# A change to a kernel

A Trainium2 kernel in raw Bass. Each change is traced through the code before it is run; then its result is given, and at the end why.

## The inputs

From the reference program:

~~~python
D_MODEL = 1024
BATCH = 1
SEQ = 512
DEPTH = 2
GRID_W = 64
CTX_LEN = 256
N_MIXERS = 2
N_LAYERS_A = (DEPTH + N_MIXERS - 1) // N_MIXERS
N_LAYERS_B = DEPTH // N_MIXERS
N_MOD = 6
NORM_EPS = 1e-6
CHUNK = 128
GMLP_WIDTH = 2 * D_MODEL
GMLP_GROUP_CH = 128
GMLP_GROUPS = GMLP_WIDTH // GMLP_GROUP_CH
LN_EPS = 1e-5
RWKV_HEAD = 64
RWKV_HEADS = D_MODEL // RWKV_HEAD
DECAY_LORA = 64
AAA_LORA = 64
GATE_LORA = 160
GN_EPS = 64e-5
N_DIR = 2
N_GROUPS = 4
EXPERTS_PER_GROUP = 8
N_EXPERTS = N_GROUPS * EXPERTS_PER_GROUP
EXPERT_HIDDEN = 512
TOP_K = 2
MOE_BLOCK = 128
HEAD_DIM = 64
BLOCK = 128
A_HEADS = 8
A_KV_HEADS = 2
A_WINDOW = 128
B_HEADS = 8
B_CONFIGS = ((128, 1), (512, 4), (2048, 16))
NUM_BUCKETS = 32
MAX_DISTANCE = 2048
C_HEADS = 16
C_Q_RANK = 256
C_KV_RANK = 128
C_NOPE = 64
C_ROPE = 32
C_V = 64
ROPE_THETA = 10000.0
EPS = 1e-6
A_WIDTH = A_HEADS * HEAD_DIM
A_KV_WIDTH = A_KV_HEADS * HEAD_DIM
B_WIDTH = B_HEADS * HEAD_DIM
AB_WIDTH = A_WIDTH + B_WIDTH
def setup_inputs(seed=0):
    out = dict(first_inputs(seed))
    for name, value in second_inputs(seed + 1).items():
        if name != "x":
            out[name + "_2"] = value
    return out
def setup_inputs(seed=0):
    import zlib
    import numpy as np
    out = dict(_drawn_inputs(seed))
    spreads = {}
    factors = {'ga_b_in': 4.689,
     'ga_ln_g': 3.171,
     'ga_ln_b': 8.0,
     'ga_b_out': 4.057,
     'rw_w1': 6.46,
     'rw_w2': 7.443,
     'rw_a1': 2.755,
     'rw_k_k': 2.849,
     'rw_ln_g': 2.81,
     'rw_ln_b': 8.0,
     'moe_b_grp': 4.407,
     'moe_b_exp': 7.235,
     'norm_w_2': 8.0,
     'ab_sinks_2': 8.0,
     'c_q_norm_2': 8.0,
     'c_kv_norm_2': 8.0,
     'final_norm_2': 2.817}
    for name, (base, spread) in spreads.items():
        noise = np.random.default_rng([zlib.crc32(name.encode()), seed]).standard_normal(out[name].shape)
        drawn = base * np.exp(spread * noise) if base else spread * noise
        out[name] = jnp.asarray(drawn.astype(out[name].dtype))
    for name, factor in factors.items():
        out[name] = (out[name] * factor).astype(out[name].dtype)
    return out
~~~

## The kernel

This version passes the check below. Parts that the changes do not touch are left out, as marked.

~~~python
from contextlib import ExitStack, contextmanager
import numpy as np
import concourse.bass as bass
from concourse import mybir
P = 128
F32 = mybir.dt.float32
I32 = mybir.dt.int32
U32 = mybir.dt.uint32
ALU = mybir.AluOpType
ACT = mybir.ActivationFunctionType
AX = mybir.AxisListType.X
D = 1024
KD = D // P
T = 512
TC = 256
NT = T // P
NTA = (T + TC) // P
TA = T + TC
# ... lines 19 to 24 left out
def signals(nc, names, soft=None):
    soft = soft or {}
    with ExitStack() as held:
        sems = [soft[n] if n in soft else held.enter_context(nc.semaphore(n)) for n in names.split()]
# ... lines 29 to 32 left out
            def _(sp):
                for s in hard:
                    sp.sem_clear(s)
            if len(hard) < len(sems):
                @block.gpsimd
                def _(pool):
                    pool.dma_reset()
                    for n in names.split():
                        if n in soft:
                            pool.sem_clear(soft[n])
# ... lines 43 to 53 left out
    return bass.AP(tensor=ap.tensor, offset=ap.offset + offset, ap=[[0, parts], [1, n]])
def side_by_side(parts):
    where, cols, at = {}, [], 0
# ... lines 57 to 63 left out
    return side_by_side({"ident": i == j, "before": i < j, "ones": np.ones((P, P)), "iota": np.tile(np.arange(32), (P, 1))})
def scan_constants():
    i, j = np.meshgrid(np.arange(P), np.arange(P), indexing="ij")
    at, to = np.meshgrid(np.arange(P) % CHUNK, np.arange(CHUNK), indexing="ij")
# ... lines 68 to 70 left out
        "scan_keep": np.tile((np.arange(TA) % CHUNK != 0), (P, 1)),
# ... lines 72 to 81 left out
CHUNK = 64
# ... lines 83 to 86 left out
SCAN_WHERE, SCAN_CONST = scan_constants()
# ... lines 88 to 90 left out
        sb = lambda name, shape, dt=F32: held.enter_context(nc.sbuf_tensor(name, shape, dt))
        self.x = sb("x_tokens", [P, NTA, D])
        self.const = sb("const_cols", [P, CONST.shape[1]])
        self.ps = held.enter_context(nc.psum_tensor("banks", [P, 8, HALF], F32))
# ... lines 95 to 98 left out
    def c(self, name, parts=P):
        at, n = WHERE[name]
        return self.const[0:parts, at:at + n]
# ... lines 102 to 106 left out
            def _(sp):
                sp.dma_start(core.x[:, 0:NT, :], ins["x"].rearrange("a (t p) d -> p (a t) d", p=P)).then_inc(loaded, 16)
                sp.dma_start(core.x[:, NT:NTA, :], ins["ctx"].rearrange("a (t p) d -> p (a t) d", p=P)).then_inc(loaded, 16)
                sp.dma_start(core.const[:, :], ins["const"]).then_inc(loaded, 16)
                sp.wait_ge(loaded, 48)
# ... lines 112 to 117 left out
        sb = lambda name, shape, dt=F32: held.enter_context(nc.sbuf_tensor(name, shape, dt))
# ... lines 119 to 124 left out
        c_in, silu_done, c_turned, c_ready, cleared, bias_in, w0, w1, w2, w_used, product, taken, chain_s, scaled, stored = sems
# ... lines 126 to 199 left out
def norm_turn(core, tiles, gains, shifts, eps, hT, keep=None, then_load=None):
# ... lines 201 to 208 left out
        sb = lambda name, shape, dt=F32: held.enter_context(nc.sbuf_tensor(f"{name}_{tag}", shape, dt))
        spread = sb("spread_rows", [P, len(srcs), D])
# ... lines 211 to 215 left out
        spread_in, squared, rooted, rstd_ready, scaled, h_ready, turned, moved_low, moved_high, kept0, kept1, chain_s, act_s = sems
# ... lines 217 to 219 left out
            def _(sp):
                for k, (ap, at) in enumerate(srcs):
                    sp.dma_start(spread[:, k, :], rows(ap, at, D)).then_inc(spread_in, 16)
                if then_load is not None:
                    sp.wait_ge(h_ready, n)
                    then_load(sp)
                if keep is not None:
                    sp.wait_ge(kept[0], 16 * ((n + 1) // 2))
                    sp.wait_ge(kept[1], 16 * (n // 2))
# ... lines 229 to 294 left out
def gmlp(core, hT):
# ... lines 296 to 302 left out
    with ExitStack() as held:
        sb = lambda name, shape, dt=F32: held.enter_context(nc.sbuf_tensor(name, shape, dt))
# ... lines 305 to 346 left out
            def _(pool):
                with nc.allow_non_contiguous_dma(reason="2048 bias values, one by one"):
                    pool.dma_start(b_u[:, :], ins["ga_b_in"][0, 0:W].rearrange("(k p) -> p k", p=P)).then_inc(cols_in, 16)
# ... lines 350 to 439 left out
        with nc.Block() as block:
# ... lines 441 to 453 left out
            def _(dve):
                chain = Chain(dve, chain_s)
# ... lines 456 to 495 left out
E = 32
# ... lines 497 to 501 left out
def moe(core, layer, nt):
# ... lines 503 to 505 left out
    with ExitStack() as held:
        sb = lambda name, shape, dt=F32: held.enter_context(nc.sbuf_tensor(f"{name}_{layer}", shape, dt))
# ... lines 508 to 514 left out
        index = sb("cell_index", [P, nb, 2], I32)
# ... lines 516 to 537 left out
        sb = lambda name, shape, dt=F32: held.enter_context(nc.sbuf_tensor(f"{name}_{layer}", shape, dt))
# ... lines 539 to 589 left out
            def _(act):
                act.wait_ge(shifted, 1)
                act.activation(grp[:, 3, :, :], grp[:, 0, :, :], ACT.Exp).then_inc(exp_done, 1)
                act.wait_ge(second, 1)
                act.activation(m[:, 7, :], m[:, 6, :], ACT.Exp).then_inc(exp2_done, 1)
# ... lines 595 to 661 left out
            def _(pool):
                pool.wait_ge(cells_set, 16)
                pool.wait_ge(entry_in, 16)
                pool.wait_ge(cells_ready, 1)
                for c in range(2):
                    for t in range(nt):
                        pool.indirect_dma_start(cells, bass.IndirectOffsetOnAxis(ap=cell[:, c, t:t + 1], axis=0),
                                                entry[:, c, t, :], None).then_inc(scattered, 16)
                pool.wait_ge(scattered, 16 * 2 * nt)
def experts(core, layer, nb, h_rows, y_rows, index, wg, wu, wd, gate_src, up_src, down_src, gate_in, up_in, down_in):
    nc = core.nc
    ps = core.ps
    X_LOW, X_HIGH, G, U, H, Y = 0, 1, 2, 3, 4, 5
    with ExitStack() as held:
        sb = lambda name, shape, dt=F32: held.enter_context(nc.sbuf_tensor(f"{name}_{layer}", shape, dt))
# ... lines 677 to 698 left out
            def _(sp):
                with sp.Fori(0, E // 2 - 1) as i:
                    for r in range(2):
                        sp.wait_ge(g_sum, 2 * i + (r + 1))
                        sp.dma_start(wg[:, r, :, :], gate_src[bass.ds(2 * i + (r + 2), 1)].rearrange("a p k f -> p (a k) f")).then_inc(gate_in[r], 16)
                        sp.wait_ge(u_sum, 2 * i + (r + 1))
                        sp.dma_start(wu[:, r, :, :], up_src[bass.ds(2 * i + (r + 2), 1)].rearrange("a p k f -> p (a k) f")).then_inc(up_in[r], 16)
                        sp.wait_ge(y_sum, 2 * i + (r + 1))
                        sp.dma_start(wd[:, r, :, :], down_src[bass.ds(2 * i + (r + 2), 1)].rearrange("a p k f -> p (a k) f")).then_inc(down_in[r], 16)
# ... lines 708 to 818 left out
    nc, ps = core.nc, core.ps
    with ExitStack() as held:
        sb = lambda name, shape, dt=F32: held.enter_context(nc.sbuf_tensor(f"{name}_b{layer}", shape, dt))
# ... lines 822 to 836 left out
                        def _(sp):
                            e = sp.value_load(beyond[0:1, bass.ds(b + 1, 1)], min_val=0, max_val=E - 1)
                            sp.dma_start(wg[:, 0, :, :], gate_src[bass.ds(e, 1)].rearrange("a p k f -> p (a k) f")).then_inc(w_in, 16)
                            sp.dma_start(wu[:, 0, :, :], up_src[bass.ds(e, 1)].rearrange("a p k f -> p (a k) f")).then_inc(w_in, 16)
                            sp.dma_start(wd[:, 0, :, :], down_src[bass.ds(e, 1)].rearrange("a p k f -> p (a k) f")).then_inc(w_in, 16)
                        @block.gpsimd
                        def _(pool):
                            pool.tensor_copy(lanes[:, :], index[:, bass.ds(b + E, 1), :].rearrange("p a c -> p (a c)")).then_inc(lanes_set, 1)
                            pool.wait_ge(lanes_set, 1)
                            pool.indirect_dma_start(xs[:, :], None, h_rows, bass.IndirectOffsetOnAxis(ap=lanes[:, 0:1].bitcast(U32), axis=0)).then_inc(x_in, 16)
                            pool.wait_ge(y_ready, 2)
                            pool.indirect_dma_start(y_rows, bass.IndirectOffsetOnAxis(ap=lanes[:, 1:2].bitcast(U32), axis=0), ys[:, :], None).then_inc(y_out, 16)
                            pool.wait_ge(y_out, 16)
# ... lines 850 to 871 left out
                        def _(act):
                            act.wait_ge(gu_sum, 1)
                            act.activation(sg[:, :], ps[:, 2, :], ACT.Silu).then_inc(silu_done, 1)
# ... lines 875 to 890 left out
        sb = lambda name, shape, dt=F32: held.enter_context(nc.sbuf_tensor(f"{name}_{layer}", shape, dt))
# ... lines 892 to 898 left out
            def _(sp):
                for st in range(2):
                    ap, at = mod_row(core, layer, st, 5)
                    sp.dma_start(gt[:, st, :], rows(ap, at, D)).then_inc(gate_rows_in, 16)
                for t in range(nt):
                    if t >= 2:
                        sp.wait_ge(y_added, t - 1)
                    sp.dma_start(y[:, t % 2, :, :], y_rows[0:2 * tl, :].rearrange("(c t p) d -> t p c d", c=2, p=P)[t]).then_inc(y_in[t % 2], 16)
# ... lines 907 to 917 left out
DIRS = 2
# ... lines 919 to 922 left out
CHUNKS = TA // CHUNK
LEVELS = 6
PARAMS = ("mu0", "mu1", "mu2", "mu3", "mu4", "mu5", "w0_0", "w0_1", "a0_0", "a0_1", "k_k", "k_a", "r_k", "one_less_k_a")
SQRT_E = float(np.exp(-0.5))
# ... lines 927 to 940 left out
def run(steps):
    for _ in steps:
        pass
def rwkv(core, layer):
    nc, ins = core.nc, core.ins
    with ExitStack() as held:
        sb = lambda name, shape, dt=F32: held.enter_context(nc.sbuf_tensor(name, shape, dt))
        dram = lambda name, shape: nc.dram_tensor(name, shape, F32, kind="Internal").ap()
        r_dram, k_dram = dram("r_channels", [KD, P, TA]), dram("k_channels", [KD, P, TA])
        v_dram, y_dram = dram("v_rows", [TA, D]), dram("y_rows_rwkv", [T, D])
        x_parked = dram("x_parked", [T, D])
        params = sb("channel_params", [P, len(PARAMS), KD])
# ... lines 953 to 963 left out
def projections(core, hT, params, tw, ta, tg, tg2, r_dram, k_dram, v_dram, x_parked):
    nc, ins = core.nc, core.ins
    ps = core.ps
    HT2 = TA // 2
    with ExitStack() as held:
        sb = lambda name, shape, dt=F32: held.enter_context(nc.sbuf_tensor(name, shape, dt))
# ... lines 970 to 977 left out
        params_in, small_in, w_in0, w_in1, xx_ready, mix_ready, lora_sum, lora_done, product, moved, st0, st1, st2, st3, chain_s, x_stored = s
# ... lines 979 to 984 left out
        with nc.Block() as block:
            @block.gpsimd
            def _(pool):
                with nc.allow_non_contiguous_dma(reason="vectors laid out by channel on partitions"):
                    col = lambda ap: ap.rearrange("a (k p) -> p a k", p=P)
# ... lines 990 to 1091 left out
def recurrence(core, params, tw, ta, bonus, r_dram, k_dram, v_dram, y_dram):
    nc, ins = core.nc, core.ins
    with ExitStack() as held:
        sb = lambda name, shape, dt=F32: held.enter_context(nc.sbuf_tensor(name, shape, dt))
        con = sb("scan_masks", [P, SCAN_CONST.shape[1]])
        sets = [{
            "AR": sb(f"a_and_r{q}", [P, DIRS, NTA, 2, P]),
            "B": sb(f"b_scaled{q}", [P, DIRS, TA]), "K": sb(f"k_scaled{q}", [P, DIRS, TA]),
            "V": sb(f"v_tokens_two_heads{q}", [P, NTA, P]),
            "E": sb(f"exp_whole{q}", [P, DIRS, CHUNKS]),
# ... lines 1102 to 1107 left out
        c_ = lambda name, n=1: con[:, SCAN_WHERE[name][0]:SCAN_WHERE[name][0] + n * SCAN_WHERE[name][1]]
# ... lines 1109 to 1111 left out
                def _(sp):
                    sp.dma_start(con[:, :], ins["scan_const"]).then_inc(const_in, 16)
                    sp.wait_ge(const_in, 16)
# ... lines 1115 to 1117 left out
        prepare = Prepare(core, held, c_, params, tw, ta, bonus, r_dram, k_dram, v_dram)
        def two_heads(c, q, nxt, prev):
            if nxt is not None:
                prepare.begin(nxt, sets[1 - q])
            scan = Scan(core, prev, outs[1 - q], state, y_tokens, y_dram) if prev is not None else None
            chunks(core, c_, {**sets[q], "kept": outs[q]}, scratch, scan, prepare if nxt is not None else None)
# ... lines 1124 to 1146 stand in the diff
        self.c, self.to = c, to
    def use(self, sems):
        self.s = dict(zip(self.SIGNALS.split(), sems))
    def alone(self):
        with signals(self.core.nc, self.SIGNALS) as sems:
            self.use(sems)
            with self.core.nc.Block() as block:
                @block.sync
                def _(sp):
                    self.load(sp)
                @block.tensor
                def _(pe):
                    run(self.on_tensor(pe))
                @block.scalar
                def _(act):
                    run(self.on_scalar(act))
# ... lines 1163 to 1174 stand in the diff
        s, ps, H2 = self.s, self.core.ps, TA // 2
        pe.wait_ge(s["lora_in"], 32)
        for n, (w, src) in enumerate(((self.w2, self.tw), (self.a2, self.ta))):
            for z in range(DIRS):
                part = slice(z * LORA, (z + 1) * LORA)
                if n or z:
                    pe.wait_ge(s["sig_done"], 2 * (2 * n + z))
                for half in range(2):
                    pe.matmul(ps[:, 2 + 4 * half, 0:H2], w[part, :], src[part, half * H2:(half + 1) * H2], start=True, stop=True).then_inc(s["lora_sum"], 1)
# ... lines 1184 to 1192 stand in the diff
            last = pe.matmul(ps[:, 7, 2 * t:2 * t + 2], self.kk2[:, t * P:(t + 1) * P], self.c_("head_pick"), start=True, stop=True)
        last.then_inc(s["bonus_sum"], 1)
# ... lines 1195 to 1201 stand in the diff
                    act.wait_ge(s["lora_sum"], 4 * n + 2 * z + half + 1)
# ... lines 1203 to 1306 stand in the diff
    ORDER = [CTX + LAT, CTX[::-1] + LAT[::-1]]
    NC = len(CTX)
    ROW = [slice(0, 64), slice(64, 128)]
    def __init__(self, core, c, b, S, y_tokens, y_dram):
        self.core, self.c, self.b, self.S, self.y_tokens, self.y_dram = core, c, b, S, y_tokens, y_dram
    def use(self, sems):
        self.s = dict(zip(self.SIGNALS.split(), sems))
    def alone(self):
        with signals(self.core.nc, self.SIGNALS) as sems:
# ... lines 1316 to 1318 left out
                def _(sp):
                    self.store(sp)
                @block.tensor
                def _(pe):
                    run(self.on_tensor(pe))
                @block.scalar
                def _(act):
                    self.on_scalar(act)
                @block.vector
                def _(dve):
                    run(self.on_vector(dve))
    def store(self, sp):
        sp.wait_ge(self.s["y_moved"], 1)
        sp.dma_start(self.y_dram.rearrange("(t p) d -> p t d", p=P)[:, :, bass.ds(self.c * P, P)], self.y_tokens[:, :, :]).then_inc(self.s["y_stored"], 16)
        sp.wait_ge(self.s["y_stored"], 16)
    def on_tensor(self, pe):
        s, ps, b, S, NC, row = self.s, self.core.ps, self.b, self.S, self.NC, self.ROW
        for j in range(CHUNKS):
            if j:
                pe.wait_ge(s["state"], DIRS * j)
# ... lines 1339 to 1346 left out
            if j >= NC:
                if j > NC:
                    pe.wait_ge(s["y_added"], DIRS * (j - NC))
# ... lines 1350 to 1360 left out
    def on_vector(self, dve):
        s, ps, b, S, NC = self.s, self.core.ps, self.b, self.S, self.NC
        dve.memset(S[:, :, :, :], 0.0).then_inc(s["state_set"], 1)
        for j in range(CHUNKS):
# ... lines 1365 to 1368 left out
                    dve.scalar_tensor_tensor(S[:, z, (j + 1) % 2, :], ps[:, 3, z * CHUNK:(z + 1) * CHUNK], b["E"][:, z, ch:ch + 1], b["G"][:, z, ch, :],
                                             ALU.mult, ALU.add).then_inc(s["state"], 1)
            if j >= NC:
                dve.wait_ge(s["read"], j - NC + 1)
                if j > NC:
                    dve.wait_ge(s["y_added"], DIRS * (j - NC))
# ... lines 1375 to 1379 left out
    def on_scalar(self, act):
        act.wait_ge(self.s["y_turned"], 1)
        act.activation(self.y_tokens[:, :, :].rearrange("p t c -> p (t c)"), self.core.ps[:, 3, :], ACT.Copy).then_inc(self.s["y_moved"], 1)
def chunk_scratch(sb):
    two = lambda name, shape: [sb(f"{name}{h}", shape) for h in range(2)]
    LR, MR = two("l_and_rb", [P, 4, 2, CHUNK]), two("m_and_rk", [P, 4, 2, CHUNK])
# ... lines 1386 to 1391 left out
def chunks(core, c_, b, scratch, scan, prepare):
    nc, ps = core.nc, core.ps
    PAIRS = [(4, 5), (0, 1), (2, 3)]
    out = b["kept"]
    with ExitStack() as held:
# ... lines 1397 to 1404 left out
        s = held.enter_context(signals(nc, "products by_dve by_act by_pool dve_chain pool_chain" + (" " + Scan.SIGNALS if scan else "")
                                       + (" " + Prepare.SIGNALS if prepare else "")))
        products, by_dve, by_act, by_pool, chain_s, pool_s = s[:6]
        rest = 6
        if scan:
            rest += len(Scan.SIGNALS.split())
            scan.use(s[6:rest])
# ... lines 1412 to 1417 stand in the diff
        by_dir = lambda ap: ap.rearrange("p (z t) c -> p z t c", z=DIRS)
        both = lambda name, n, w: c_(name, n).rearrange("p (z c) -> p z c", z=DIRS)[:, :, 0:w].unsqueeze(2).to_broadcast([P, DIRS, 2, w])
        fours = lambda ap, w=CHUNK: ap.rearrange("p (u c) -> p u c", c=w)
        with nc.Block() as block:
            @block.sync
            def _(sp):
                if prepare:
                    prepare.load(sp)
                if scan:
                    scan.store(sp)
            @block.tensor
            def _(pe):
                ahead = prepare.on_tensor(pe) if prepare else nothing
                behind = scan.on_tensor(pe) if scan else nothing
                for rnd, pair in enumerate(PAIRS):
# ... lines 1433 to 1436 left out
                    wait = lambda sem, order, name, back=0: pe.wait_ge(sem, order.of(name, rnd - back)) if rnd >= back else None
                    ar = 2 if lat else 1
# ... lines 1439 to 1470 left out
                    for n in lv:
# ... lines 1472 to 1482 left out
                        for h in range(2):
# ... lines 1484 to 1487 left out
                                        pe.matmul(ps[row[cc], 4 * h, u * CHUNK:(u + 1) * CHUNK], XX[h][row[cc], 1, u, :], Z[h][row[cc], u, :], start=True, stop=True)
                            for u in range(4):
                                for cc in range(2):
# ... lines 1491 to 1497 stand in the diff
                            next(ahead, None)
                    if rnd == 2 and prepare:
                        if scan:
                            pe.wait_ge(scan.s["y_added"], DIRS * 2 * NT)
# ... lines 1502 to 1508 stand in the diff
                    for h in range(2):
                        wait(by_dve, DVE, f"XX{LEVELS - 1}_{h}")
# ... lines 1511 to 1548 left out
                run(ahead)
                run(behind)
            @block.vector
            def _(dve):
                do = Chain(dve, chain_s)
# ... lines 1554 to 1559 stand in the diff
                    for h in range(2):
                        dve.wait_ge(products, PE.of("P1", rnd))
                        DVE.mark(dve.tensor_tensor(by_dir(LR[h][:, :, :, :].rearrange("p u a c -> p u (a c)")[:, :, 0:wide]),
                                                   by_dir(fours(ps[:, 4 * h, :], P)[:, :, 0:wide]), both("lt0", 4, wide), ALU.mult), by_dve, f"LR_{h}")
                    for h in range(2):
                        dve.wait_ge(products, PE.of("XA", rnd))
                        DVE.mark(dve.tensor_tensor(by_dir(XX[h][:, 0, :, :]), by_dir(fours(ps[:, 4 * h + 1, 0:4 * CHUNK])), both("x0", 2, CHUNK), ALU.mult),
                                 by_dve, f"XA_{h}")
                    for h in range(2):
                        dve.wait_ge(products, PE.of("P2", rnd))
                        DVE.mark(dve.tensor_tensor(by_dir(MR[h][:, :, :, :].rearrange("p u a c -> p u (a c)")[:, :, 0:wide]),
                                                   by_dir(fours(ps[:, 4 * h + 2, :], P)[:, :, 0:wide]), both("lt0", 4, wide), ALU.mult), by_dve, f"MR_{h}")
                    for n in lv:
                        for h in range(2):
                            dve.wait_ge(products, PE.of(f"XX{n}_{h}", rnd))
# ... lines 1575 to 1584 stand in the diff
                            for z in range(DIRS):
                                at = out["Q"][:, z, pair[0] * P:(pair[1] + 1) * P].rearrange("p (t a c) -> p t a c", a=2, c=CHUNK)[:, :, cc, :]
                                dve.tensor_tensor(at, fours(ps[:, 4 * cc, 2 * z * CHUNK:(2 * z + 2) * CHUNK]),
                                                  b["AR"][:, z, pair[0]:pair[1] + 1, 1, inner[cc]], ALU.add)
                        at = slice(2 * pair[0] + cc, 2 * pair[1] + cc + 1, 2)
# ... lines 1590 to 1593 left out
                    dve.wait_ge(products, PE.of("F", rnd))
# ... lines 1595 to 1603 left out
            def _(act):
                copy = lambda dst, src: act.activation(dst, src, ACT.Copy)
                ahead = prepare.on_scalar(act) if prepare else nothing
                for rnd, pair in enumerate(PAIRS):
                    need = lambda name: act.wait_ge(products, PE.of(name, rnd))
# ... lines 1609 to 1616 left out
                        ACTS.mark(copy(AM[h][:, :, 1, :], fours(ps[:, 4 * h + 2, 0:4 * CHUNK])), by_act, f"MV_{h}")
                    for n in lv:
# ... lines 1619 to 1632 stand in the diff
                    need("YC")
                    if pair[0] < NT:
                        for cc in range(2):
                            at = out["Y"][:, pair[0] * P:(pair[1] + 1) * P].rearrange("p (t a c) -> p t a c", a=2, c=CHUNK)[:, :, cc, :]
                            last = copy(at, fours(ps[:, 4 * cc + 1, 0:2 * CHUNK]))
                        ACTS.mark(last, by_act, "YC")
# ... lines 1639 to 1650 stand in the diff
                    for h in range(2):
                        L = by_dir(LR[h][:, :, 0, :])
                        pool.wait_ge(by_dve, DVE.of(f"LR_{h}", rnd))
                        POOL.mark(pool.tensor_tensor(by_dir(LQ[h][:, 1, :, :]), L, quarters(1), ALU.mult), by_pool, f"LQ1_{h}")
                        do(pool.tensor_tensor(by_dir(XX[h][:, 1, :, :]), L, quarters(0), ALU.mult))
                        pool.wait_ge(by_dve, DVE.of(f"XA_{h}", rnd))
                        xx = XX[h][:, :, :, :].rearrange("p a u c -> p (a u) c")
                        POOL.mark(pool.tensor_tensor(xx, xx, ident, ALU.add), by_pool, f"XX0_{h}")
                    for n in lv[1:]:
                        for h in range(2):
# ... lines 1661 to 1666 stand in the diff
    with ExitStack() as held:
        sb = lambda name, shape, dt=F32: held.enter_context(nc.sbuf_tensor(name, shape, dt))
# ... lines 1669 to 1671 left out
        spread = sb("head_gain_bias", [P, 3, D])
# ... lines 1673 to 1681 left out
        with nc.Block() as block:
            @block.sync
            def _(sp):
                for n, (ap, at) in enumerate(((ins["rw_ln_g"], 0), (ins["rw_ln_b"], 0), mod_row(core, layer, 0, 2))):
                    sp.dma_start(spread[:, n, :], rows(ap, at, D)).then_inc(small_in, 16)
# ... lines 1687 to 1778 left out
A_HEADS, B_HEADS, C_HEADS = 8, 8, 16
# ... lines 1780 to 1804 left out
def norm_in_place(core, gain, dst=None):
# ... lines 1806 to 1808 left out
        sb = lambda name, shape, dt=F32: held.enter_context(nc.sbuf_tensor(f"{name}_{tag}", shape, dt))
# ... lines 1810 to 1816 left out
            def _(sp):
                sp.dma_start(g[:, :], rows(*gain, D)).then_inc(gain_in, 16)
                if dst is not None:
                    for t in range(NT):
                        sp.wait_ge(x_ready, t + 1)
                        sp.dma_start(dst[t * P:(t + 1) * P, :], core.x[:, t, :]).then_inc(stored, 16)
                    sp.wait_ge(stored, 16 * NT)
            @block.scalar
            def _(act):
                do = Chain(act, act_s)
                for t in range(NT):
                    do(act.activation(junk[:, :], core.x[:, t, :], ACT.Square, accum_out=ss[:, t:t + 1]))
                act.sem_inc(squared, 1)
                act.wait_ge(rooted, 1)
                act.activation(ss[:, :], ss[:, :], ACT.Sqrt).then_inc(root_ready, 1)
# ... lines 1832 to 1842 left out
def attention(core, tag, units, w, w_out, w_in):
    nc, ps = core.nc, core.ps
    n = len(units)
    with ExitStack() as held:
        sb = lambda name, shape, dt=F32: held.enter_context(nc.sbuf_tensor(f"{name}_{tag}", shape, dt))
# ... lines 1848 to 1854 left out
        with nc.Block() as block:
            @block.sync
            def _(sp):
                sp.dma_start(w[:, :, :], w_out.rearrange("(k p) n -> p k n", p=P)).then_inc(w_in, 16)
# ... lines 1859 to 1884 left out
            def _(dve):
                do = Chain(dve, chain_s)
                for i in range(n + 4):
                    if i < n:
                        _, _, bias, scale, _, sink, _ = units[i]
# ... lines 1890 to 1925 left out
    nc, ps = core.nc, core.ps
    with ExitStack() as held:
        sb = lambda name, shape, dt=F32: held.enter_context(nc.sbuf_tensor(f"{name}_{tag}", shape, dt))
# ... lines 1929 to 1956 left out
            def _(act):
                for t in range(NT):
                    if t >= 2:
                        act.wait_ge(out_sum, 2 * (t - 1))
                    act.wait_ge(turned, 2 * t + 2)
                    act.activation(oT[:, t % 2, 4:8, :].rearrange("p k c -> p (k c)"), ps[:, 1, :], ACT.Copy).then_inc(high, 1)
# ... lines 1963 to 1983 left out
def window_layer(core):
    nc, ins, ps = core.nc, core.ins, core.ps
    with ExitStack() as held:
        sb = lambda name, shape, dt=F32: held.enter_context(nc.sbuf_tensor(name, shape, dt))
# ... lines 1988 to 1991 left out
        bias = sb("bias_tables", [P, 2, A_HEADS, T])
# ... lines 1993 to 2015 left out
    nc, ins, ps = core.nc, core.ins, core.ps
    with ExitStack() as held:
        sb = lambda name, shape, dt=F32: held.enter_context(nc.sbuf_tensor(name, shape, dt))
# ... lines 2019 to 2056 left out
            def _(sp):
                for n, parts in enumerate(LOADS):
                    if n >= RING:
                        sp.wait_ge(product, last_of(n - RING))
                    for c0, cols, at in parts:
                        sp.dma_start(ring[:, n % RING, :, at:at + cols], w[:, :, c0:c0 + cols]).then_inc(w_in[n % RING], 16)
# ... lines 2063 to 2097 left out
            def _(act):
                for i, (n, kind, at, cols, dst) in enumerate(SUMS):
                    act.wait_ge(product, i + 1)
                    src = ps[:, i % BANKS, :] if kind == "ch" else ps[:, i % BANKS, 0:cols]
                    act.activation(dst, src, ACT.Silu if n >= 5 else ACT.Copy).then_inc(moved, 1)
            @block.vector
            def _(dve):
                for j in range(4):
                    n = SPAN // 2
                    dve.wait_ge(e_sum, j + 1)
                    dve.tensor_copy(by_dist[:, j // 2, (j % 2) * n:(j % 2 + 1) * n], ps[0:A_HEADS, 6 + j % 2, 0:n]).then_inc(e_moved, 1)
                for g in range(TABLES):
                    dve.wait_ge(table_sum, g + 1)
                    dve.tensor_copy(bias[:, g // A_HEADS, g % A_HEADS, :], ps[:, 6 + g % 2, :]).then_inc(table_ready, 1)
def latent_layer(core):
    nc, ins, ps = core.nc, core.ins, core.ps
    with ExitStack() as held:
        sb = lambda name, shape, dt=F32: held.enter_context(nc.sbuf_tensor(name, shape, dt))
# ... lines 2116 to 2132 left out
def latent_inputs(core, hT, qT, kT, v, z, con):
    nc, ins, ps = core.nc, core.ins, core.ps
    HF = ROPE // 2
    with ExitStack() as held:
        sb = lambda name, shape, dt=F32: held.enter_context(nc.sbuf_tensor(name, shape, dt))
# ... lines 2138 to 2158 left out
        with nc.Block() as block:
            @block.gpsimd
            def _(pool):
                with nc.allow_non_contiguous_dma(reason="512 positions, by token on partitions"):
                    pool.dma_start(pos_i[:, :], ins["positions_2"].rearrange("a (t p) -> p (a t)", p=P)).then_inc(pos_in, 16)
# ... lines 2164 to 2261 left out
            def _(dve):
# ... lines 2263 to 2298 left out
                tmp = turns[:, :, 0, :]
# ... lines 2300 to 2336 left out
        core = Core(nc, held, ins)
# ... lines 2338 to 2363 left out
    for layer, tiles in ((0, NTA), (1, NT)):
# ... lines 2365 to 2373 left out
~~~

## The check

Each version is built for the chip and then run in the instruction-level simulator with its race detector on. The run must end, and the outputs must be finite and agree with the reference within bounds. A version can fail by a data race, a semaphore race, a deadlock, NaN or inf, wrong values, a read of memory that it has not written, or a refusal by the build. The simulator fills memory that was never written with NaN and refuses most reads of bytes that still belong to an earlier tile. The race detector takes semaphore waits and drains, with what follows from them, as order. Queue order serves between TensorE's matmuls and transposes, except in the row-tile case below; on another engine it does not order a compute instruction's write after an earlier compute instruction's read, whatever the distance. It also counts as data races, when nothing orders them, two engines on one PSUM bank and 32-partition quadrant, reads included; two matmuls from different row tiles of one tiling mode into one bank and quadrant; and two Pool instructions in which different Q7 cores both read or both write the same 16 partitions, the cores being counted from each operand's start partition. A wait on an engine's compute instruction covers its earlier compute instructions. Most reads of SBUF or PSUM bytes last written under another tensor's name are refused, padding included.

## Change 1, to the kernel above

~~~diff
--- before.py
+++ after.py
@@ -1124,23 +1124,24 @@
         prepare.begin(0, sets[0])
         prepare.alone()
         two_heads(0, 0, 1, None)
-        with nc.Fori(0, KD // 2 - 1) as i:
-            two_heads(i * 2 + 1, 1, i * 2 + 2, i * 2)
-            two_heads(i * 2 + 2, 0, i * 2 + 3, i * 2 + 1)
-        two_heads(KD - 1, 1, None, KD - 2)
+        for c in range(1, KD):
+            two_heads(c, c % 2, c + 1 if c + 1 < KD else None, c - 1)
         Scan(core, KD - 1, outs[1], state, y_tokens, y_dram).alone()
 class Prepare:
-    SIGNALS = "rk_in lora_in v_in lora_sum sig_done kk_ready norm_sum norm_sq norm_root chain cum_ready exps_done exps_used prod_ready bonus_sum"
+    SIGNALS = ("rk_in lora_in v_in cols_ready lora_sum sig_done kk_ready norm_sum norm_root norm_inv norm_wide norm_back kk_unit cum_ready before_ready "
+               "exps_done mod_ready k_changed kk_a ar_ready kms_ready prod_ready bonus_sum chain pool_chain_p act_chain_p")
     def __init__(self, core, held, c_, params, tw, ta, bonus, r_dram, k_dram, v_dram):
         self.core, self.c_, self.params, self.tw, self.ta, self.bonus = core, c_, params, tw, ta, bonus
         self.r_dram, self.k_dram, self.v_dram = r_dram, k_dram, v_dram
         sb = lambda name, shape: held.enter_context(core.nc.sbuf_tensor(name, shape, F32))
         scratch = core.x[:, :, :].rearrange("p t d -> p (t d)")
-        self.r, self.k, self.kk, self.kk2, self.km, self.kms, self.tmp, self.before = \
+        self.r, self.k, self.kk, self.kk2, self.km0, self.km1, self.mod0, self.mod1 = \
             (scratch[:, n * TA:(n + 1) * TA] for n in range(8))
-        self.cum, self.e_neg = sb("log_decay_sum", [P, TA]), sb("exp_minus_cum", [P, TA])
+        self.cum, self.e_neg = sb("decay_sum", [P, DIRS, TA]), sb("exp_minus_cum", [P, DIRS, TA])
         self.lg, self.a = sb("log_decay", [P, DIRS, TA]), sb("a_gate", [P, DIRS, TA])
-        self.tot = sb("log_decay_whole", [P, CHUNKS])
+        self.tot = sb("decay_whole", [P, DIRS, CHUNKS])
+        self.norm = sb("kk_norm", [P, NTA, 2])
+        self.tiny = sb("kk_tiny", [P, 1])
         self.w2, self.a2 = sb("lora_w2", [P, P]), sb("lora_a2", [P, P])
         self.pc = sb("params_here", [P, len(PARAMS)])
     def begin(self, c, to):
@@ -1163,12 +1164,15 @@
                 @block.vector
                 def _(dve):
                     run(self.on_vector(dve))
+                @block.gpsimd
+                def _(pool):
+                    run(self.on_pool(pool))
     def load(self, sp):
         s, ins, c = self.s, self.core.ins, self.c
-        sp.dma_start(self.r, self.r_dram[bass.ds(c, 1)].rearrange("a p t -> p (a t)")).then_inc(s["rk_in"], 16)
         sp.dma_start(self.k, self.k_dram[bass.ds(c, 1)].rearrange("a p t -> p (a t)")).then_inc(s["rk_in"], 16)
         sp.dma_start(self.w2[:, :], ins["rw_w2"][0].rearrange("z r d -> (z r) d")[:, bass.ds(c * P, P)]).then_inc(s["lora_in"], 16)
         sp.dma_start(self.a2[:, :], ins["rw_a2"][0].rearrange("z r d -> (z r) d")[:, bass.ds(c * P, P)]).then_inc(s["lora_in"], 16)
+        sp.dma_start(self.r, self.r_dram[bass.ds(c, 1)].rearrange("a p t -> p (a t)")).then_inc(s["rk_in"], 16)
         sp.dma_start(self.to["V"][:, :, :], self.v_dram.rearrange("(t p) d -> p t d", p=P)[:, :, bass.ds(c * P, P)]).then_inc(s["v_in"], 16)
         sp.wait_ge(s["v_in"], 16)
     def on_tensor(self, pe):
@@ -1184,9 +1188,14 @@
                 yield
         pe.wait_ge(s["kk_ready"], 1)
         pe.wait_ge(s["sig_done"], 8)
-        for half in range(2):
-            last = pe.matmul(ps[:, 2 + 4 * half, 0:H2], self.c_("head_ones"), self.kk2[:, half * H2:(half + 1) * H2], start=True, stop=True)
+        for t in range(NTA):
+            last = pe.matmul(ps[:, 2, 2 * t:2 * t + 2], self.kk2[:, t * P:(t + 1) * P], self.c_("head_pick"), start=True, stop=True)
         last.then_inc(s["norm_sum"], 1)
+        yield
+        pe.wait_ge(s["norm_wide"], 1)
+        for t in range(NTA):
+            last = pe.transpose(ps[:, 2 + 4 * (t // 3), (t % 3) * P:(t % 3 + 1) * P], self.kk2[:, t * P:(t + 1) * P], self.core.c("ident"))
+        last.then_inc(s["norm_back"], 1)
         yield
         pe.wait_ge(s["prod_ready"], 1)
         for t in range(NT):
@@ -1195,7 +1204,12 @@
         yield
     def on_scalar(self, act):
         s, ps, H2, pc = self.s, self.core.ps, TA // 2, self.pc
-        act.wait_ge(s["cum_ready"], 1)
+        col = lambda name: pc[:, PARAMS.index(name):PARAMS.index(name) + 1]
+        act.wait_ge(s["cols_ready"], 1)
+        act.wait_ge(s["rk_in"], 16)
+        act.activation(self.kk, self.k, ACT.Copy, scale=col("k_k"))
+        act.activation(self.kk2, self.k, ACT.Square, scale=col("k_k")).then_inc(s["kk_ready"], 1)
+        yield
         for n, (dst, at) in enumerate(((self.lg, 6), (self.a, 8))):
             for z in range(DIRS):
                 for half in range(2):
@@ -1203,104 +1217,105 @@
                     act.activation(dst[:, z, half * H2:(half + 1) * H2], ps[:, 2 + 4 * half, 0:H2], ACT.Sigmoid,
                                    bias=pc[:, at + z:at + z + 1]).then_inc(s["sig_done"], 1)
                 yield
-        act.wait_ge(s["norm_sq"], 1)
-        act.activation(self.tmp, self.tmp, ACT.Sqrt).then_inc(s["norm_root"], 1)
+        act.wait_ge(s["norm_sum"], 1)
+        act.activation(self.norm[:, :, :].rearrange("p t h -> p (t h)"), ps[:, 2, 0:2 * NTA], ACT.Sqrt, bias=self.tiny[:, :]).then_inc(s["norm_root"], 1)
+        act.wait_ge(s["sig_done"], 8)
+        act.activation(self.mod0, self.a[:, 0, :], ACT.Identity, scale=col("k_a"), bias=col("one_less_k_a")).then_inc(s["mod_ready"], 1)
+        yield
+        act.wait_ge(s["norm_inv"], 1)
+        act.activation(self.kk2.rearrange("p (t h c) -> p t h c", t=NTA, h=2), self.norm[:, :, :].unsqueeze(3).to_broadcast([P, NTA, 2, 64]),
+                       ACT.Copy).then_inc(s["norm_wide"], 1)
+        yield
+        act.activation(self.mod1, self.a[:, 1, :], ACT.Identity, scale=col("k_a"), bias=col("one_less_k_a")).then_inc(s["mod_ready"], 1)
         yield
         for z in range(DIRS):
-            act.wait_ge(s["cum_ready"], z + 2)
-            if z:
-                act.wait_ge(s["exps_used"], 1)
-            act.activation(self.e_neg[:, :], self.cum[:, :], ACT.Exp, scale=-1.0).then_inc(s["exps_done"], 1)
+            cum, before = self.cum[:, z, :], self.lg[:, z, :]
+            act.wait_ge(s["cum_ready"], z + 1)
+            act.activation(self.e_neg[:, z, :], cum, ACT.Exp, scale=SQRT_E).then_inc(s["exps_done"], 1)
             yield
-            act.activation(self.before, self.before, ACT.Exp).then_inc(s["exps_done"], 1)
+            act.wait_ge(s["before_ready"], z + 1)
+            act.activation(before, before, ACT.Exp, scale=-SQRT_E).then_inc(s["exps_done"], 1)
             yield
-            act.activation(self.to["E"][:, z, :], self.tot[:, :], ACT.Exp)
+            act.activation(self.to["E"][:, z, :], self.tot[:, z, :], ACT.Exp, scale=-SQRT_E)
             act.wait_ge(s["exps_done"], 3 * z + 1)
-            act.activation(self.cum[:, :], self.cum[:, :], ACT.Exp).then_inc(s["exps_done"], 1)
+            act.activation(cum, cum, ACT.Exp, scale=-SQRT_E).then_inc(s["exps_done"], 1)
             yield
     def on_vector(self, dve):
         s, ps, H2, b, pc = self.s, self.core.ps, TA // 2, self.to, self.pc
-        r, k, kk, kk2, km, kms, tmp, before = self.r, self.k, self.kk, self.kk2, self.km, self.kms, self.tmp, self.before
-        cum, tot, lg, a = self.cum[:, :], self.tot[:, :], self.lg, self.a
+        r, kk, kk2, km = self.r, self.kk, self.kk2, [self.km0, self.km1]
         by_chunk = lambda ap: ap.rearrange("p (c t) -> p c t", t=CHUNK)
         spread = lambda ap: ap.unsqueeze(2).to_broadcast([P, CHUNKS, CHUNK])
         tiles = lambda ap: ap.rearrange("p (t c) -> p t c", c=P)
         col = lambda name: pc[:, PARAMS.index(name):PARAMS.index(name) + 1]
         do = Chain(dve, s["chain"])
-        def sums(z):
-            L = lg[:, z, :]
+        dve.memset(self.tiny[:, :], 1e-12)
+        do(dve.tensor_copy(pc[:, :], self.params[:, :, bass.ds(self.c, 1)].rearrange("p n a -> p (n a)")))
+        dve.sem_inc(s["cols_ready"], 1)
+        yield
+        for z in range(DIRS):
             dve.wait_ge(s["sig_done"], 2 * z + 2)
-            do(dve.tensor_scalar(L, L, -SQRT_E, None, ALU.mult))
+            do(dve.tensor_tensor_scan(self.cum[:, z, :], self.c_("scan_keep"), self.lg[:, z, :], 0.0, ALU.mult, ALU.add))
+            do(dve.tensor_copy(self.tot[:, z, :], by_chunk(self.cum[:, z, :])[:, :, CHUNK - 1]))
+            if z == 0:
+                dve.sem_inc(s["cum_ready"], 1)
             yield
-            do(dve.tensor_tensor_scan(cum, self.c_("scan_keep"), L, 0.0, ALU.mult, ALU.add))
-            yield
-            do(dve.tensor_copy(tot, by_chunk(cum)[:, :, CHUNK - 1]))
-            if z:
-                do(dve.tensor_tensor(cum, L, cum, ALU.subtract))
-                yield
-                do(dve.tensor_tensor(by_chunk(cum), by_chunk(cum), spread(tot), ALU.add))
-                yield
-            do(dve.tensor_tensor(before, cum, L, ALU.subtract))
-            dve.sem_inc(s["cum_ready"], 1)
-            yield
-        def changed_k(z):
-            dve.wait_ge(s["sig_done"], 4 + 2 * z + 2)
-            do(dve.tensor_scalar(tmp, a[:, z, :], col("k_a"), col("one_less_k_a"), ALU.mult, ALU.add))
-            yield
-            do(dve.tensor_tensor(km, k, tmp, ALU.mult))
-            yield
-            if z == 0:
-                do(dve.tensor_copy(kms, km))
-            else:
-                do(dve.tensor_tensor(kms, kms, km, ALU.add))
-            yield
-        def scaled(z):
-            do(dve.tensor_tensor(tmp, kk, a[:, z, :], ALU.mult))
-            yield
-            ar = b["AR"][:, z, :, :, :]
+        cum = self.cum[:, 1, :]
+        do(dve.tensor_tensor(cum, self.lg[:, 1, :], cum, ALU.subtract))
+        yield
+        do(dve.tensor_tensor(by_chunk(cum), by_chunk(cum), spread(self.tot[:, 1, :]), ALU.add))
+        dve.sem_inc(s["cum_ready"], 1)
+        yield
+        dve.wait_ge(s["norm_root"], 1)
+        dve.reciprocal(self.norm[:, :, :], self.norm[:, :, :]).then_inc(s["norm_inv"], 1)
+        yield
+        dve.wait_ge(s["norm_back"], 1)
+        for half in range(2):
+            at = slice(half * H2, (half + 1) * H2)
+            last = dve.tensor_tensor(kk[:, at], ps[:, 2 + 4 * half, 0:H2], kk[:, at], ALU.mult)
+        do(last)
+        dve.sem_inc(s["kk_unit"], 1)
+        yield
+        for z in range(DIRS):
             dve.wait_ge(s["exps_done"], 3 * z + 1)
-            do(dve.tensor_tensor(b["B"][:, z, :], tmp, self.e_neg[:, :], ALU.mult))
-            yield
-            do(dve.tensor_tensor(b["K"][:, z, :], km, self.e_neg[:, :], ALU.mult))
+            dve.wait_ge(s["k_changed"], z + 1)
+            dve.tensor_tensor(b["K"][:, z, :], km[z], self.e_neg[:, z, :], ALU.mult)
             yield
             dve.wait_ge(s["exps_done"], 3 * z + 2)
-            do(dve.scalar_tensor_tensor(ar[:, :, 0, :], tiles(kk), -1.0, tiles(before), ALU.mult, ALU.mult))
+            dve.scalar_tensor_tensor(b["AR"][:, z, :, 0, :], tiles(kk), -1.0, tiles(self.lg[:, z, :]), ALU.mult, ALU.mult)
             yield
-            dve.wait_ge(s["exps_done"], 3 * z + 3)
-            do(dve.tensor_tensor(ar[:, :, 1, :], tiles(r), tiles(cum), ALU.mult))
-            dve.sem_inc(s["exps_used"], 1)
+            dve.wait_ge(s["kk_a"], z + 1)
+            dve.tensor_tensor(b["B"][:, z, :], self.a[:, z, :], self.e_neg[:, z, :], ALU.mult)
             yield
-        do(dve.tensor_copy(pc[:, :], self.params[:, :, bass.ds(self.c, 1)].rearrange("p n a -> p (n a)")))
-        dve.sem_inc(s["cum_ready"], 1)
-        dve.wait_ge(s["rk_in"], 32)
-        do(dve.tensor_scalar(kk, k, col("k_k"), None, ALU.mult))
-        yield
-        do(dve.tensor_tensor(kk2, kk, kk, ALU.mult))
-        dve.sem_inc(s["kk_ready"], 1)
-        yield
-        yield from sums(0)
-        yield from changed_k(0)
-        dve.wait_ge(s["norm_sum"], 1)
-        for half in range(2):
-            last = dve.tensor_scalar(tmp[:, half * H2:(half + 1) * H2], ps[:, 2 + 4 * half, 0:H2], 1e-12, None, ALU.add)
-        do(last)
-        dve.sem_inc(s["norm_sq"], 1)
-        yield
-        dve.wait_ge(s["norm_root"], 1)
-        do(dve.reciprocal(tmp, tmp))
-        yield
-        do(dve.tensor_tensor(kk, kk, tmp, ALU.mult))
-        yield
-        yield from scaled(0)
-        yield from sums(1)
-        yield from changed_k(1)
-        yield from scaled(1)
-        do(dve.scalar_tensor_tensor(kk2, kms, col("r_k"), r, ALU.mult, ALU.mult))
-        dve.sem_inc(s["prod_ready"], 1)
+        dve.wait_ge(s["kms_ready"], 1)
+        dve.scalar_tensor_tensor(kk2, self.mod0, col("r_k"), r, ALU.mult, ALU.mult).then_inc(s["prod_ready"], 1)
         yield
         dve.wait_ge(s["bonus_sum"], 1)
         do(dve.tensor_copy(self.bonus[:, :, bass.ds(self.c * 2, 2)], ps[:, 7, 0:2 * NT].rearrange("p (t h) -> p t h", h=2)))
         yield
+    def on_pool(self, pool):
+        s, b = self.s, self.to
+        km, mod = [self.km0, self.km1], [self.mod0, self.mod1]
+        tiles = lambda ap: ap.rearrange("p (t c) -> p t c", c=P)
+        for z in range(DIRS):
+            pool.wait_ge(s["cum_ready"], z + 1)
+            pool.tensor_tensor(self.lg[:, z, :], self.cum[:, z, :], self.lg[:, z, :], ALU.subtract).then_inc(s["before_ready"], 1)
+            yield
+        for z in range(DIRS):
+            pool.wait_ge(s["mod_ready"], z + 1)
+            pool.tensor_tensor(km[z], self.k, mod[z], ALU.mult).then_inc(s["k_changed"], 1)
+            yield
+        pool.wait_ge(s["k_changed"], 2)
+        pool.tensor_tensor(self.mod0, self.km0, self.km1, ALU.add).then_inc(s["kms_ready"], 1)
+        yield
+        pool.wait_ge(s["kk_unit"], 1)
+        for z in range(DIRS):
+            pool.tensor_tensor(self.a[:, z, :], self.kk, self.a[:, z, :], ALU.mult).then_inc(s["kk_a"], 1)
+            yield
+        pool.wait_ge(s["rk_in"], 32)
+        for z in range(DIRS):
+            pool.wait_ge(s["exps_done"], 3 * z + 3)
+            pool.tensor_tensor(b["AR"][:, z, :, 1, :], tiles(self.r), tiles(self.cum[:, z, :]), ALU.mult).then_inc(s["ar_ready"], 1)
+            yield
 class Scan:
     SIGNALS = "state_set stepped state read y_added y_turned y_moved y_stored"
     CTX, LAT = list(range(2 * NT, 2 * NTA)), list(range(2 * NT))
@@ -1412,6 +1427,7 @@
         if prepare:
             prepare.use(s[rest:])
         nothing = iter(())
+        IDLE = [(0, 1), (0, 2), (1, 1)]
         units = [(z, ti) for z in range(DIRS) for ti in range(2)]
         row = inner = [slice(0, 64), slice(64, 128)]
         quads = [(h, cc) for h in range(2) for cc in range(2)]
@@ -1491,7 +1507,7 @@
                                     last = pe.matmul(ps[row[cc], 4 * h, (4 + u) * CHUNK:(5 + u) * CHUNK], Z[h][row[cc], u, :], XX[h][row[cc], 1, u, :], start=True, stop=True)
                             PE.mark(last, products, f"XX{n}_{h}")
                         next(behind, None)
-                        if rnd == 0:
+                        if rnd == 0 or (rnd == 1 and n == 1):
                             if n == 1 and prepare:
                                 wait(by_act, ACTS, "MV_0")
                                 wait(by_act, ACTS, "MV_1")
@@ -1502,7 +1518,9 @@
                         next(ahead)
                     wait(by_act, ACTS, "MV_0")
                     if rnd == 0 and prepare:
-                        pe.wait_ge(prepare.s["norm_sq"], 1)
+                        pe.wait_ge(prepare.s["norm_root"], 1)
+                    if rnd == 1 and prepare:
+                        pe.wait_ge(prepare.s["kk_unit"], 1)
                     for u, (z, ti) in enumerate(units):
                         last = pe.transpose(ps[:, 2, u * P:(u + 1) * P], b["K"][:, z, tok(ti)], core.c("ident"))
                     PE.mark(last, products, "TK")
@@ -1554,6 +1572,7 @@
                 ahead = prepare.on_vector(dve) if prepare else nothing
                 behind = scan.on_vector(dve) if scan else nothing
                 dve.tensor_copy(out["E"][:, :, :], b["E"][:, :, :])
+                next(ahead, None)
                 for rnd, pair in enumerate(PAIRS):
                     lat = pair[0] < NT
                     wide = 2 * CHUNK if lat else CHUNK
@@ -1575,10 +1594,9 @@
                             at = slice(0 if n < LEVELS - 1 else 4 * CHUNK, 8 * CHUNK)
                             x = XX[h][:, :, :, :].rearrange("p a u c -> p (a u c)")[:, at]
                             DVE.mark(dve.tensor_tensor(x, ps[:, 4 * h, at], x, ALU.add), by_dve, f"XX{n}_{h}")
-                            if h == 0 and n < LEVELS - 1:
-                                next(ahead, None)
                         next(behind, None)
-                        next(ahead, None)
+                        if (rnd, n) not in IDLE:
+                            next(ahead, None)
                     dve.wait_ge(products, PE.of("G", rnd))
                     for cc in range(2):
                         if lat:
@@ -1619,14 +1637,12 @@
                         for h in range(2):
                             need(f"Z{n}_{h}")
                             ACTS.mark(copy(Z[h][:, :, :].rearrange("p u c -> p (u c)"), ps[:, 4 * h + 1, 0:4 * CHUNK]), by_act, f"Z{n}_{h}")
-                        if (rnd == 0 and n <= 4) or (rnd == 2 and n <= 3):
+                        if rnd < 2 or n <= 2:
                             next(ahead, None)
                     if rnd == 2 and scan:
                         scan.on_scalar(act)
                     need("TK")
                     ACTS.mark(copy(Kk[:, :, :].rearrange("p u c -> p (u c)"), ps[:, 2, :]), by_act, "TK")
-                    if rnd == 0:
-                        next(ahead, None)
                     for h in range(2):
                         need(f"WU_{h}")
                         ACTS.mark(copy(WU[:, :, :, h, :], ps[:, 4 * h + 1, :].rearrange("p (u a c) -> p u a c", u=4, a=2)), by_act, f"WU_{h}")
@@ -1639,12 +1655,13 @@
                     else:
                         ACTS.skip(act, by_act, "YC")
                     if rnd == 0:
-                        for _ in range(3):
+                        for _ in range(2):
                             next(ahead, None)
                 run(ahead)
             @block.gpsimd
             def _(pool):
                 do = Chain(pool, pool_s)
+                ahead = prepare.on_pool(pool) if prepare else nothing
                 quarters = lambda n: c_(f"q1_{n}", 2).rearrange("p (z c) -> p z c", z=DIRS).unsqueeze(2).to_broadcast([P, DIRS, 2, CHUNK])
                 ident = c_("ident64").unsqueeze(1).to_broadcast([P, 8, CHUNK])
                 for rnd, pair in enumerate(PAIRS):
@@ -1661,6 +1678,12 @@
                             if n > 2:
                                 pool.wait_ge(products, PE.of(f"Z{n - 2}_{h}", rnd))
                             POOL.mark(pool.tensor_tensor(by_dir(LQ[h][:, n % 2, :, :]), by_dir(LR[h][:, :, 0, :]), quarters(n), ALU.mult), by_pool, f"LQ{n}_{h}")
+                        if rnd:
+                            next(ahead, None)
+                    if rnd == 0:
+                        next(ahead, None)
+                        next(ahead, None)
+                run(ahead)
 def rwkv_out(core, layer, tg, tg2, bonus, v_dram, y_dram, x_parked):
     nc, ins, ps = core.nc, core.ins, core.ps
     HEADS = 2 * KD
~~~

### Trace

1. Hunks in order.
 - `recurrence`: the `Fori` over channel groups becomes a Python loop over `c` in 1..7, with sets `c % 2`.
 - `Prepare`: new SIGNALS; scratch slots 4 to 7 become `km0, km1, mod0, mod1`; `cum`, `e_neg`, `tot` gain a direction axis; `norm` and `tiny` are new.
 - `alone`: a Pool stream is added.
 - `load`: `k` goes first and `r` fourth, both on `rk_in`.
 - `on_tensor`: the norm goes through `head_pick` into bank 2, then transposes into banks 2 and 6.
 - `on_scalar`, `on_vector`, `on_pool`: the work is redistributed.
 - `chunks` on PE: an extra `ahead` step at rnd 1, n 1; TK waits for `norm_root` (rnd 0) and `kk_unit` (rnd 1).
 - `chunks` on DVE, ACT and Pool: the places of `next(ahead)` change.

2. Loop change. `range(1, 8)` gives (1,1,2,0), (2,0,3,1), ..., (7,1,None,6). The old sequence was the same, with KD - 1 = 7 on set 1. `bass.ds(c, 1)` takes a Python number, as the old edge calls did. The last `Scan(core, KD - 1, outs[1], ...)` matches set 1. Closed.

3. Arithmetic. `lg` now keeps the bare sigmoid; `cum` is its running sum, and every Exp carries ±SQRT_E. For z = 1, L - cum + tot is the reverse inclusive sum, and `before` is cum - L. The norm is Sqrt(sum + 1e-12), then the reciprocal. It is widened to [token, t, h, 64] and transposed to [channel, token], three tiles of 128 per bank, which equals H2 = 384. `kms` becomes km0 + km1 in `mod0`. B is (kk·a)·e_neg. The values agree.

4. In-place writes. Does ACT overwrite `cum` before Pool has read it for `before`? ACT waits `before_ready` z + 1 ahead of `activation(before, ...)`, and the Exp into `cum` comes later still, behind exps_done 3z + 1. Pool's `AR` waits exps_done 3z + 3, the increment of that Exp. `mod0` is overwritten by Pool's sum after k_changed 2, so its read by Pool is finished. `kk2` goes Square, matmul, widen, transpose, product, with norm_sum, norm_root, norm_inv, norm_wide and norm_back between. `tiny` is memset ahead of a `do(...)` and `cols_ready`. These close.

5. `rk_in`. `load` issues `self.k ... then_inc(s["rk_in"], 16)` and later `self.r ... then_inc(s["rk_in"], 16)`, with no wait between. ACT now does `act.wait_ge(s["rk_in"], 16)` and reads `self.k`. Can the 16 be made of parts from both transfers? The Trainium skill's DMA page says that a DMA's engines post their increments independently, and that two DMAs in flight on one semaphore can fill a count before the first has fully landed. The old wait was for 32. This stays open as a possible semaphore race, in `alone()` as well.

6. Generator steps of ACT, to place `norm_root`. The yields of the new `on_scalar` are: kk and kk2 (1); four sigmoid groups (2 to 5); Sqrt with `norm_root` and mod0 (6); `norm_wide` (7); mod1 (8); then three for each direction (9 to 14).

7. How many trips has `lv`? DVE marks `XX{LEVELS - 1}` inside the loop, and the PE waits on it afterwards, so n = 5 belongs to it. Pool issues LQ1 before its loop and runs `lv[1:]` with `n > 2` guarding Z{n - 2}, so `lv` starts at 1. That gives n = 1..5.
 The old ACT counts confirm it: 4 steps in the loop of rnd 0, 1 after TK, 3 after YC and 3 in rnd 2 make 11, exactly the old yields (4 + 1 + 6). The new counts are 5 + 2 + 5 + 2 = 14, exactly the new yields. No hidden step on ACT is needed or left over.
 On the PE, five steps in rnd 0 are four LoRA groups and the norm matmuls. The step at rnd 1, n 1 is the transposes, and the explicit one at rnd 2 is the bonus.

8. Rnd 0 of the first `chunks` with a prepare, from `two_heads(0, 0, 1, None)`.
 ACT: n = 1 runs step 1; n = 2..5 run steps 2 to 5, the sigmoids. Then, in program order, `need("TK")`, the copy of `Kk`, the WU copies, and `ACTS.skip` for YC because the pair is (4, 5). Only then comes `for _ in range(2): next(ahead, None)`, whose first step holds the Sqrt with `.then_inc(s["norm_root"], 1)`. The former `if rnd == 0: next(ahead, None)` after TK is removed, and it too stood after the wait.

9. PE in the same round: after the five levels, `wait(by_act, ACTS, "MV_0")`, then `pe.wait_ge(prepare.s["norm_root"], 1)`, then the four transposes and `PE.mark(last, products, "TK")`. Does anything else raise `norm_root`? Only the ACT line in `on_scalar`; DVE waits on it for its reciprocal. The old wait was `norm_sq`, which DVE raised, so it did not depend on ACT getting past TK.

10. The cycle. PE stands at `norm_root` >= 1. ACT stands at `act.wait_ge(products, PE.of("TK", 0))`, which needs TK from the PE, and the Sqrt is behind that wait on the same in-order ACT stream. Could `alone()` have left `norm_root` at 1? `chunks` opens its own `signals(nc, ...)`, whose SP part runs `sem_clear` over its semaphores on leaving, as that of `alone()` did, and `prepare.use(s[rest:])` takes those. So the value starts at 0 and nobody moves. This does not depend on timing.

11. Does `alone()` itself finish? ACT's Sqrt there follows only `norm_sum`; PE waits kk_ready, sig_done and norm_wide in order; DVE and Pool chain forward through cum_ready, before_ready, mod_ready and kk_unit. No loop appears there, so the run reaches the first `chunks`.

12. Remaining places. In rnd 1 the PE's transposes into banks 2 and 6 stand behind MV_0 and MV_1, and TK of rnd 1 waits `kk_unit`, which DVE raises after reading both banks. Pool's operands are all in SBUF, so its lack of PSUM access is kept. The Sqrt bias is a [128, 1] SBUF operand, legal on ACT.

13. Weighing. Two faults stand: the shared `rk_in` count of 16, a possible early pass that the detector may report, and the cycle PE(TK) → norm_root → ACT → need(TK) → PE. The second is certain on every schedule, in the first `chunks` call. The forecast is a hang there, with the semaphore race on `rk_in` as the alternative.

Verdict before the run: it deadlocks (chance of passing: 3 in 100).

### Result

The version failed with a semaphore race.

~~~text
SemaphoreRace: Activation (I-4832) waits for semaphore $254 rk_in >= 16, which can be met by SP (I-4788) (incremented it to 16) and also by SP (I-4791) (incremented it to 32): on hardware the wait may pass after either.
~~~

## Trying a fix

Step 5 found it: `rk_in` ($254) >= 16 is ACT's wait I-4832; I-4788 loads `k`, I-4791 `r`. Each load needs its own semaphore. `prod_ready`'s product reads `r` unguarded, so it needs a wait. Steps 8 to 10's cycle is cured too.

~~~diff
--- before.py
+++ after.py
@@ -1129,5 +1129,5 @@
         Scan(core, KD - 1, outs[1], state, y_tokens, y_dram).alone()
 class Prepare:
-    SIGNALS = ("rk_in lora_in v_in cols_ready lora_sum sig_done kk_ready norm_sum norm_root norm_inv norm_wide norm_back kk_unit cum_ready before_ready "
+    SIGNALS = ("k_in r_in lora_in v_in cols_ready lora_sum sig_done kk_ready norm_sum norm_root norm_inv norm_wide norm_back kk_unit cum_ready before_ready "
                "exps_done mod_ready k_changed kk_a ar_ready kms_ready prod_ready bonus_sum chain pool_chain_p act_chain_p")
     def __init__(self, core, held, c_, params, tw, ta, bonus, r_dram, k_dram, v_dram):
@@ -1170,8 +1170,8 @@
     def load(self, sp):
         s, ins, c = self.s, self.core.ins, self.c
-        sp.dma_start(self.k, self.k_dram[bass.ds(c, 1)].rearrange("a p t -> p (a t)")).then_inc(s["rk_in"], 16)
+        sp.dma_start(self.k, self.k_dram[bass.ds(c, 1)].rearrange("a p t -> p (a t)")).then_inc(s["k_in"], 16)
         sp.dma_start(self.w2[:, :], ins["rw_w2"][0].rearrange("z r d -> (z r) d")[:, bass.ds(c * P, P)]).then_inc(s["lora_in"], 16)
         sp.dma_start(self.a2[:, :], ins["rw_a2"][0].rearrange("z r d -> (z r) d")[:, bass.ds(c * P, P)]).then_inc(s["lora_in"], 16)
-        sp.dma_start(self.r, self.r_dram[bass.ds(c, 1)].rearrange("a p t -> p (a t)")).then_inc(s["rk_in"], 16)
+        sp.dma_start(self.r, self.r_dram[bass.ds(c, 1)].rearrange("a p t -> p (a t)")).then_inc(s["r_in"], 16)
         sp.dma_start(self.to["V"][:, :, :], self.v_dram.rearrange("(t p) d -> p t d", p=P)[:, :, bass.ds(c * P, P)]).then_inc(s["v_in"], 16)
         sp.wait_ge(s["v_in"], 16)
@@ -1207,5 +1207,5 @@
         col = lambda name: pc[:, PARAMS.index(name):PARAMS.index(name) + 1]
         act.wait_ge(s["cols_ready"], 1)
-        act.wait_ge(s["rk_in"], 16)
+        act.wait_ge(s["k_in"], 16)
         act.activation(self.kk, self.k, ACT.Copy, scale=col("k_k"))
         act.activation(self.kk2, self.k, ACT.Square, scale=col("k_k")).then_inc(s["kk_ready"], 1)
@@ -1217,5 +1217,6 @@
                     act.activation(dst[:, z, half * H2:(half + 1) * H2], ps[:, 2 + 4 * half, 0:H2], ACT.Sigmoid,
                                    bias=pc[:, at + z:at + z + 1]).then_inc(s["sig_done"], 1)
-                yield
+                if n == 0 or z == 0:
+                    yield
         act.wait_ge(s["norm_sum"], 1)
         act.activation(self.norm[:, :, :].rearrange("p t h -> p (t h)"), ps[:, 2, 0:2 * NTA], ACT.Sqrt, bias=self.tiny[:, :]).then_inc(s["norm_root"], 1)
@@ -1288,4 +1289,5 @@
             yield
         dve.wait_ge(s["kms_ready"], 1)
+        dve.wait_ge(s["r_in"], 16)
         dve.scalar_tensor_tensor(kk2, self.mod0, col("r_k"), r, ALU.mult, ALU.mult).then_inc(s["prod_ready"], 1)
         yield
@@ -1312,5 +1314,5 @@
             pool.tensor_tensor(self.a[:, z, :], self.kk, self.a[:, z, :], ALU.mult).then_inc(s["kk_a"], 1)
             yield
-        pool.wait_ge(s["rk_in"], 32)
+        pool.wait_ge(s["r_in"], 16)
         for z in range(DIRS):
             pool.wait_ge(s["exps_done"], 3 * z + 3)
@@ -1428,5 +1430,5 @@
             prepare.use(s[rest:])
         nothing = iter(())
-        IDLE = [(0, 1), (0, 2), (1, 1)]
+        IDLE = [(0, 1), (0, 2), (1, 1), (2, 1), (2, 2)]
         units = [(z, ti) for z in range(DIRS) for ti in range(2)]
         row = inner = [slice(0, 64), slice(64, 128)]
~~~

Each load now has its own count, and DVE waits for `r`. Dropping the yield after the last sigmoid puts the Sqrt before `need("TK")`. The old DVE schedule needed 30 steps before the last TK but printed 27, so left-out lines likely hold more. Two idle slots in the last round keep `bonus_sum` from being awaited too early. The risks are those unseen slots, one more semaphore, and a hidden race. Chance of passing: 66 in 100.

The patched version passed the check.

The run confirms the whole patch in the simulator; it was not run on a chip. It cures the race: each load has its own semaphore, and every printed reader of `r` has a wait behind its load. The merged Sqrt step and the two idle slots were not tested alone. The slots rest on a guess at left-out DVE steps.

## Why change 1 failed

The rule that decides the case is the detector's: a wait must not be reachable through different increments that nothing orders. The Trainium skill's DMA page supports it: a transfer's engines post their increments independently, so two DMAs in flight on one semaphore can fill a count before the first has landed. ACT could likewise square a stale `k` on a chip, so the harm is real. Before the change DVE waited for 32, the sum of both loads, so no partial count was trusted.

That same wait had also covered DVE's own reads of `r`. In the failing version DVE read `r` for `kk2` right after its wait for `kms_ready`, and none of its waits follows from r's load. The rule for this second fault is that a reader on another engine needs a wait that follows from the load's completion. No run reported it, since the race came first.

The trace in hindsight. Step 5 had the reported fault, down to "in `alone()` as well", but left it open. Step 13 then ranked it as "a possible early pass" below the cycle. Step 11 had already argued that `alone()` runs to its end before any `chunks` call, and `prepare.alone()` contains the 16-wait; the detector judges whether different increments can meet a wait, so no unlucky timing is needed. That order put the race first. The reported instruction is likely the one in `alone()`, though the message does not say.

The cycle of steps 8 to 10 holds on the printed lines, but no run showed it. The patched version does not have it: the Sqrt now shares a step with the last sigmoids, which ACT takes in the levels of round 0, ahead of `need("TK")`.

Step 4 closed `kk2` at "product" without asking who orders the load of `r` before DVE's `scalar_tensor_tensor(kk2, self.mod0, col("r_k"), r, ...)`. The only waiter for 32 was Pool, after `kk_a`.

To carry over. When two DMAs share one semaphore and a wait asks only for the first one's share, it is a semaphore race unless the second one's increments are ordered after the wait or after the first one's increments. When such a wait replaces one for the total, also check that every reader of the second buffer still has a wait that follows from its load.
